# A change to a kernel

A Trainium2 kernel in Tile. Each change is traced through the code before it is run; then its result is given, and at the end why.

## The inputs

From the reference program:

~~~python
D_MODEL = 1024
BATCH = 1
SEQ = 512
DEPTH = 2
GRID_W = 64
CTX_LEN = 256
N_EVEN = (DEPTH + 1) // 2
N_ODD = DEPTH // 2
MIX_W = D_MODEL
EPS = 1e-6
DA_HEADS = 4
DA_V_DIM = (MIX_W // 2) // DA_HEADS
DA_QK_DIM = DA_V_DIM // 2
DA_QK_W = DA_HEADS * 2 * DA_QK_DIM
DA_V_W = DA_HEADS * DA_V_DIM
Q_BLOCK = 128
ROPE_THETA = 10000.0
POOL_WINDOWS = (2, 4, 8, 16)
POOL_W = MIX_W // 2
POOL_GDIM = POOL_W // len(POOL_WINDOWS)
EV_IN_W = 2 * DA_QK_W + DA_V_W + POOL_W
HG_HEAD_DIM = 128
HG_HEADS = MIX_W // HG_HEAD_DIM
HG_CHUNK = 64
HG_IN_W = 5 * MIX_W
D_FF = 2816
CONV_W = 3
kernel_name = "hybrid_diffattn_pool_hgrn2_dit_block"
_drawn_inputs = setup_inputs
def setup_inputs(seed: int = 0) -> dict:
    key = jax.random.key(seed)
    ks = jax.random.split(key, 26)
    f32 = jnp.float32
    def nrm(k, shape, scale):
        return jax.random.normal(k, shape, f32) * scale
    D = D_MODEL
    return {
        "x": nrm(ks[0], (BATCH, SEQ, D), 1.0),
        "c": nrm(ks[1], (BATCH, D), 1.0),
        "ctx": nrm(ks[2], (BATCH, CTX_LEN, D), 1.0),
        "c_ctx": nrm(ks[3], (D,), 1.0),
        "w_mod": nrm(ks[4], (DEPTH, D, 6 * D), 0.5 * D ** -0.5),
        "b_mod": nrm(ks[5], (DEPTH, 6 * D), 0.02),
        "ev_w_in": nrm(ks[6], (N_EVEN, D, EV_IN_W), D ** -0.5),
        "ev_w_out": nrm(ks[7], (N_EVEN, DA_V_W + POOL_W, D), (DA_V_W + POOL_W) ** -0.5),
        "da_lq1": nrm(ks[8], (N_EVEN, DA_QK_DIM), 0.1),
        "da_lk1": nrm(ks[9], (N_EVEN, DA_QK_DIM), 0.1),
        "da_lq2": nrm(ks[10], (N_EVEN, DA_QK_DIM), 0.1),
        "da_lk2": nrm(ks[11], (N_EVEN, DA_QK_DIM), 0.1),
        "da_subln": 1.0 + nrm(ks[12], (N_EVEN, DA_V_W), 0.02),
        "pool_w": nrm(ks[13], (N_EVEN, len(POOL_WINDOWS), POOL_GDIM, POOL_GDIM), POOL_GDIM ** -0.5),
        "pool_scale": 1.0 + nrm(ks[14], (N_EVEN, POOL_W), 0.02),
        "hg_w_in": nrm(ks[15], (N_ODD, D, HG_IN_W), D ** -0.5),
        "hg_w_out": nrm(ks[16], (N_ODD, MIX_W, D), MIX_W ** -0.5),
        "hg_lb_logits": nrm(ks[17], (2, DEPTH, MIX_W), 0.5),
        "hg_norm": 1.0 + nrm(ks[18], (N_ODD, MIX_W), 0.02),
        "ffn_w_up": nrm(ks[19], (DEPTH, D, 2 * D_FF), D ** -0.5),
        "ffn_conv_w": nrm(ks[20], (DEPTH, CONV_W, 2 * D_FF), CONV_W ** -0.5),
        "ffn_conv_b": nrm(ks[21], (DEPTH, 2 * D_FF), 0.02),
        "ffn_w_down": nrm(ks[22], (DEPTH, D_FF, D), D_FF ** -0.5),
        "final_norm": 1.0 + nrm(ks[23], (D,), 0.02),
    }
def setup_inputs(seed=0):
    import zlib
    import numpy as np
    out = dict(_drawn_inputs(seed))
    spreads = {}
    factors = {'da_lq1': 5.851,
     'da_lk1': 64.0,
     'da_lq2': 64.0,
     'da_subln': 28.25,
     'pool_scale': 89.039,
     'hg_lb_logits': 7.671,
     'hg_norm': 151.909,
     'ffn_conv_b': 41.233,
     'final_norm': 25.593,
     'da_lk2': 8.0,
     'ctx': 4.205}
    for name, (base, spread) in spreads.items():
        noise = np.random.default_rng([zlib.crc32(name.encode()), seed]).standard_normal(out[name].shape)
        drawn = base * np.exp(spread * noise) if base else spread * noise
        out[name] = __import__('jax').numpy.asarray(drawn.astype(out[name].dtype))
    for name, factor in factors.items():
        out[name] = (out[name] * factor).astype(out[name].dtype)
    return out
~~~

## The kernel

This version passes the check below. Parts that the changes do not touch are left out, as marked.

~~~python
import math
from contextlib import ExitStack
import numpy as np
import concourse.bass as bass
import concourse.tile as tile
from concourse import mybir
from concourse.masks import make_identity
from concourse._compat import with_exitstack
F32 = mybir.dt.float32
F32R = mybir.dt.float32r
U32 = mybir.dt.uint32
I32 = mybir.dt.int32
# ... lines 13 to 15 left out
PSUM = bass.MemoryType.PSUM
P = 128
D = 1024
KT = D // P
NL = 512
NC = 256
NT = NL + NC
NU = NT + 24
# ... lines 24 to 31 left out
SEGS = ((0, NL), (NL, NC))
LAT = SEGS[:1]
HALF = ((0, NC), (NC, NC))
THIRD = HALF + SEGS[1:]
# ... lines 36 to 41 left out
def constants():
# ... lines 43 to 46 left out
    for p in range(P):
        axis, half, j = (p // 32) % 2, (p // 16) % 2, p % 16
# ... lines 49 to 51 left out
        if half == 0:
# ... lines 53 to 55 left out
    for g, w in enumerate(WINDOWS):
# ... lines 57 to 60 left out
    for n, m in enumerate(LEVELS[2:]):
# ... lines 62 to 66 left out
def run(units):
    for _, unit in units:
        unit()
def mix(units, more):
    total, part = sum(cost for cost, _ in units), sum(cost for cost, _ in more)
    out, more, a, b = [], list(more), 0, 0
    for cost, unit in units:
        out.append((cost, unit))
        a += cost
        while more and b * total < a * part:
            b += more[0][0]
            out.append(more.pop(0))
# ... lines 79 to 82 left out
        at = len(out)
# ... lines 84 to 89 left out
def weave(steps, n, units, power=1.0):
    total, done = sum(cost for cost, _ in units), 0
    units = hoist(units)
    for i in range(n):
        next(steps)
# ... lines 95 to 98 left out
class Net:
    def __init__(self, ctx, tc, a, dbg=None):
# ... lines 101 to 104 left out
        self.np = ctx.enter_context(tc.tile_pool(reuse_waits="tile", name="np", bufs=2))
        self.wp = ctx.enter_context(tc.tile_pool(reuse_waits="tile", name="wp", bufs=3))
# ... lines 107 to 110 left out
        self.auxtag = "aux"
        self.mstag = "pm"
        self.acc = {}
    def t(self, pool, shape, tag, dt=F32, **kw):
        self.n += 1
        return pool.tile(shape, dt, tag=tag, name=f"{tag}_{self.n}", **kw)
    def mm(self, out, lhsT, rhs, start, stop):
        return self.nc.tensor.matmul(out, lhsT=lhsT, rhs=rhs, start=start, stop=stop)
    def load_cols(self, src, c0):
        raw = self.t(self.wp, [P, KT, 256], "raw", bufs=2)
        self.nc.sync.dma_start(raw, src[:, c0:c0 + 256].rearrange("(k p) c -> p k c", p=P))
        return raw
    def load_rows(self, src, r0):
        raw = self.t(self.wp, [P, 2, D], "raw", bufs=2)
        self.nc.sync.dma_start(raw, src[r0:r0 + 256, :].rearrange("(k p) c -> p k c", p=P))
        return raw
    def split(self, view, pool=None, shape=None, tag="w", eng=None, tags=None, bufs=(None, None), follow=()):
        pool = pool or self.wp
        shape = shape or [P, KT, P]
        hi, lo = (self.t(pool, shape, x, F32R, bufs=n) for x, n in zip(tags or (tag + "h", tag + "l"), bufs))
        insts = (self.nc.scalar.activation(hi, view, AF.Copy),
                 (eng or self.nc.vector).tensor_tensor(lo, view, hi.bitcast(F32), op=ALU.subtract))
        for inst, prev in zip(insts, follow):
            self.after(inst, prev)
        return hi, lo
    def col_tiles(self, src, c0, raw=None):
        raw = raw or self.load_cols(src, c0)
        return [self.split(raw[:, :, j * P:(j + 1) * P]) for j in range(2)]
    def row_tiles(self, src, r0, **kw):
        raw = self.load_rows(src, r0)
        return [self.split(raw[:, j, :], shape=[P, D], **kw) for j in range(2)]
    def up(self, w, out, seg, ks=range(KT)):
        o, n = seg
        wh, wl = w
        for k in ks:
# ... lines 146 to 154 stand in the diff
        for i, ((wh, wl), (gh, gl)) in enumerate(zip(ws, gs)):
            if len(gh.shape) == 2:
                gh, gl = gh[:, o:o + n], gl[:, o:o + n]
            elif n < NL:
                gh, gl = gh[:, o // NC, :], gl[:, o // NC, :]
            self.mm(out, wh[:, c], gh, i == 0, False)
            self.mm(out, wh[:, c], gl, False, False)
            self.mm(out, wl[:, c], gh, False, i == len(ws) - 1)
    def xres(self, f, seg):
        o, n = seg
        return self.xl[:, f, o:o + n] if o < NL else self.xc[:, f, :]
    def residual(self, f, out, seg, gate):
        o, n = seg
        cond = 0 if o < NL else 1
        x = self.xres(f, seg)
        self.nc.vector.scalar_tensor_tensor(x, in0=out, scalar=gate[:, f, cond:cond + 1], in1=x,
                                            op0=ALU.mult, op1=ALU.add)
    def warm(self, n, prev=None):
# ... lines 173 to 181 stand in the diff
                nc.sync.dma_start(row, self.a["w_mod_t"][0, (2 * b + j) * P:(2 * b + j + 1) * P, :])
            raws = [self.t(pool, [P, 4, 256], "mraw", bufs=4) for _ in range(2)]
            for half in range(2):
# ... lines 185 to 213 stand in the diff
            last = self.mm(pm[:, 256 + 2 * j:258 + 2 * j], m[:, j * P:(j + 1) * P], self.sel, True, True)
        at = (l * 6 + v) * 8 + 2 * b
        nc.vector.scalar_tensor_tensor(
            self.modc[l, v][:, 2 * b:2 * b + 2, :], in0=pm[:, 256:260].rearrange("p (j c) -> p j c", c=2),
            scalar=1.0 if v in (1, 4) else 0.0, in1=self.colA[:, at:at + 2].unsqueeze(2).to_broadcast([P, 2, 2]),
            op0=ALU.add, op1=ALU.add)
        return last
    def mod_units(self, l, vs):
        raws = []
        def load(v, b):
            raws.append(self.load_cols(self.a["w_mod"][l], v * D + b * 256))
        def unit(v, b):
            if b == 0:
                self.modc[l, v] = self.t(self.cp, [P, KT, 2], f"mod{l}{v}")
            raw = raws.pop()
            self.mod_block(l, v, b, (raw[:, 0:4, :], raw[:, 4:8, :]), self.t(self.ps, [P, NL], "mm"))
        return [x for v in vs for b in range(4)
                for x in ((0.1, lambda v=v, b=b: load(v, b)), (0.8, lambda v=v, b=b: unit(v, b)))]
    def row_mod(self, l, v, f, row, conds):
        nc = self.nc
        if f == 0:
            self.modc[l, v] = self.t(self.cp, [P, KT, 2], f"mod{l}{v}")
        m = self.modc[l, v]
        for cond in range(conds):
            junk = self.t(self.np, [P, NL], "sq").bitcast(mybir.dt.bfloat16)
            nc.vector.scalar_tensor_tensor(junk, in0=row, scalar=1.0, in1=self.cb[:, cond, :], op0=ALU.mult, op1=ALU.mult,
                                           accum_out=m[:, f, cond:cond + 1])
        if f == KT - 1:
            bias = self.colA[:, (l * 6 + v) * 8:(l * 6 + v) * 8 + 8]
            for cond in range(conds):
                nc.vector.scalar_tensor_tensor(m[:, :, cond], in0=m[:, :, cond], scalar=1.0 if v in (1, 4) else 0.0,
                                               in1=bias, op0=ALU.add, op1=ALU.add)
    def row_units(self, l, vs):
        raws = []
        def load(v, f):
            raws.append(self.t(self.wp, [P, 2, D], "raw", bufs=2))
            r0 = (v * KT + f) * P
            self.nc.sync.dma_start(raws[-1], self.a["w_mod_t"][l, r0:r0 + 2 * P, :].rearrange("(k p) c -> p k c", p=P))
        def unit(v, f):
            self.row_mod(l, v, f, raws[-1][:, f % 2, :], 2)
        return [x for v in vs for f in range(0, KT, 2)
                for x in ((0.1, lambda v=v, f=f: load(v, f)), (0.1, lambda v=v, f=f: unit(v, f)), (0.1, lambda v=v, f=f: unit(v, f + 1)))]
    def mods(self, items, pool):
        raws, todo = [], [(l, v, f) for l, v in items for f in range(KT)]
        def load(n):
            while todo and len(raws) < n:
                l, v, f = todo.pop(0)
                raws.append((self.t(pool, [P, D], "mraw", bufs=3), l, v, f))
                r0 = (v * KT + f) * P
                self.nc.sync.dma_start(raws[-1][0], self.a["w_mod_t"][l, r0:r0 + P, :])
        load(2)
        yield
        while raws:
            load(3)
            row, l, v, f = raws.pop(0)
            self.row_mod(l, v, f, row, 1 if l == 1 and v > 1 else 2)
# ... lines 270 to 274 left out
    def drain(self):
        for _ in self.bg:
            pass
    def setup(self, sp):
        nc, a, cp = self.nc, self.a, self.cp
        self.ident = self.t(cp, [P, P], "ident")
        make_identity(nc, self.ident)
# ... lines 282 to 287 left out
        self.sel = self.t(self.xcp, [P, 2], "sel")
        nc.vector.tensor_reduce(self.sel, self.ident.rearrange("p (j c) -> p c j", c=32)[:, 0:2, :], axis=AX.X, op=ALU.add)
        self.xl = self.t(cp, [P, KT, NL], "xl")
        self.xc = self.t(self.xcp, [P, KT, NC], "xc")
        self.hh = self.t(cp, [P, KT, NT], "hh", F32R)
        self.hl = self.t(cp, [P, KT, NT], "hl", F32R)
        self.loaded = nc.scalar.preload_act_table_set("natural_log_exp_and_others")
        cc = self.t(sp, [P, 2, KT], "cc", bufs=1)
        nc.sync.dma_start(cc, a["cols"][:, 0:16].rearrange("p (c k) -> p c k", c=2))
        self.cols = self.t(cp, [P, 504], "cols")
        nc.scalar.dma_start(self.cols, a["cols"][:, 16:520])
        self.colA, self.colC = self.cols[:, 0:120], self.cols[:, 120:504]
        self.cs = self.t(self.xcp, [P, KT, 32], "cs")
        nc.vector.memset(self.cs, 0.0)
        e = self.t(sp, [P, 2, KT], "e", bufs=1)
        self.after(nc.scalar.activation(e, cc, AF.Exp, scale=-1.0), self.loaded)
        nc.vector.tensor_scalar(e, e, scalar1=1.0, scalar2=None, op0=ALU.add)
        nc.vector.reciprocal(e, e)
        nc.vector.tensor_tensor(self.cs[:, :, 0:2].rearrange("p k c -> p c k"), cc, e, op=ALU.mult)
        self.gain = self.t(cp, [P, 4], "gain")
        nc.vector.tensor_scalar(self.gain, self.colA[:, 96:100], scalar1=(1.0 - LINIT) * 0.5 ** 0.5, scalar2=None, op0=ALU.mult)
    def conv_col(self, l, tap, ft):
        i = (l * 3 + tap) * 44 + ft if tap < 3 else 264 + l * 44 + ft
        return self.colC[:, i:i + 1]
    def rstd(self, out, ms, scale, eps=None):
        self.after(self.nc.scalar.activation(out, ms, AF.Ln, scale=scale, bias=self.eps if eps is None else eps),
                   self.loaded)
        self.nc.scalar.activation(out, out, AF.Exp, scale=-0.5)
    def modulate(self, f, seg, l, v, r, xn):
        nc = self.nc
        o, n = seg
        cond = 0 if o < NL else 1
        sc = self.modc[l, v + 1][:, f, cond:cond + 1]
        sh = self.modc[l, v][:, f, cond:cond + 1]
        hh, hl = (x[:, f, o:o + n] for x in (self.hh, self.hl))
# ... lines 323 to 329 stand in the diff
        with ExitStack() as s:
            sp = s.enter_context(tc.tile_pool(reuse_waits="tile", name="sp", bufs=2))
            self.setup(sp)
            W, raws = a["ev_w_in"][0], {}
            def load_x(dst, src, f, n):
                nc.sync.dma_start(dst[:, f:f + n, :], src[f * P:(f + n) * P, :].rearrange("(k p) t -> p k t", p=P))
            for i in range(4):
                load_x(self.xl, a["x_t"], 2 * i, 2)
# ... lines 338 to 367 stand in the diff
                raw = raws[b][:, b % 2]
                for a0 in (1, 0):
                    nc.sync.dma_start(raw[:, :, a0, :], W[2 * b * P:2 * (b + 1) * P, 512 * a0:512 * a0 + 256].rearrange("(k p) c -> p k c", p=P))
# ... lines 371 to 406 stand in the diff
        for i, n in enumerate(("da_lq1", "da_lk1", "da_lq2", "da_lk2")):
            nc.sync.dma_start(pr[:, i, :], a[n].to_broadcast([P, 64]))
        pd = self.t(self.np, [P, 8, 64], "tmp")[:, :2, :]
        self.after(nc.vector.tensor_tensor(pd, pr[:, 0::2, :], pr[:, 1::2, :], op=ALU.mult), self.modulated)
        s = self.t(self.np, [P, 2], "sq")
        nc.vector.tensor_reduce(s, pd, axis=AX.X, op=ALU.add)
        e = self.t(self.np, [P, 2], "sq")
        self.after(nc.scalar.activation(e, s, AF.Exp), self.loaded)
        self.lam = self.t(pool, [P, 1], "lam")
        nc.vector.tensor_tensor(self.lam, e[:, 0:1], e[:, 1:2], op=ALU.subtract)
        nc.vector.tensor_scalar(self.lam, self.lam, scalar1=LINIT, scalar2=None, op0=ALU.add)
    def even_mixer(self):
        tc, nc, a = self.tc, self.nc, self.a
        with ExitStack() as s:
            kp = s.enter_context(tc.tile_pool(reuse_waits="tile", name="ev", bufs=1))
            tp = s.enter_context(tc.tile_pool(reuse_waits="tile", name="evt", bufs=2))
            self.kp, self.tmp = kp, tp
            self.mmbufs = 2
            self.c0 = self.t(kp, [P, N_C0], "c0")
            self.pw = self.t(kp, [P, 4, P], "pw")
            self.params_even(kp, tp)
            self.auxtag, self.mstag = "mm", "o"
            self.v = self.t(kp, [P, 6, 512], "v")
            W, Wo = a["ev_w_in"][0], a["ev_w_out"][0]
            q, k = {}, {}
            v0 = self.v_units(W, 0, self.load_cols(W, 1024))
            nc.sync.dma_start(self.c0, a["cst"][:, 0:N_C0])
            nc.sync.dma_start(self.pw, a["pool_w"][0].rearrange("g c d -> c g d"))
            for j in range(2):
                k[j] = self.t(tp, [P, NT], "k", bufs=2)
                nc.scalar.activation(k[j], self.k01[j][:, :NT], AF.Copy)
            for j in range(2):
                q[j] = self.t(tp, [P, NT], "q", bufs=4)
                nc.scalar.activation(q[j][:, :NL], self.q01[j], AF.Copy, scale=SC)
            self.psq_stack.close()
            self.pso = s.enter_context(tc.tile_pool(reuse_waits="tile", name="pso", bufs=2, space=PSUM))
            for j in range(2):
                out = self.t(self.ps, [P, NL], "mm")[:, :NC]
                self.up(self.wq[j], out, SEGS[1])
                nc.scalar.activation(q[j][:, NL:], out, AF.Copy, scale=SC)
            attn = self.attention(q, k)
            rows = self.row_units(0, (3, 4))
            run(mix(v0[:3], rows[:3]))
            for j in range(2):
                self.rope(k[j])
            run(mix(v0[3:5], rows[3:6]))
            self.rope(q[0])
            next(attn)
            run(v0[5:6] + rows[6:9])
            self.rope(q[1])
            run(v0[6:] + rows[9:12])
            ds, raws = {}, []
            pools = [self.pool_units(W, g, raws, ds) for g in range(4)]
# ... lines 460 to 463 left out
            weave(attn, 7, mix(mix(first, mods), rows[12:]))
            second = pools[0][0] + mix(pools[1][0][:3], pools[0][1]) + pools[1][0][3:] + mix(pools[2][0][:3], pools[1][1]) + pools[2][0][3:] + mix(pools[3][0][:3], pools[2][1]) + pools[3][0][3:] + mix(outs[:3], pools[3][1]) + outs[3:]
            quads = self.out_quads(Wo)
            cats = [(0.01, lambda h=h: self.to_cat(h, q[h], (0, NT))) for h in range(2)]
            weave(attn, 17, second + quads[:2] + quads[2:] + cats, 1.1)
            next(attn)
            last = self.out_units(Wo, 0, True)
            run(last[:3])
            next(attn)
            run(last[3:])
            self.todo = self.out_proj(a["ev_w_out"][0], 2, self.modc[0, 2], lambda seg: self.norm(seg, 0, 3), THIRD)
            self.tap("mix0")
    def to_cat(self, kt, y, seg):
        o, n = seg
        self.nc.scalar.activation(self.hh[:, kt, o:o + n], y, AF.Copy)
        self.nc.vector.tensor_tensor(self.hl[:, kt, o:o + n], y, self.hh[:, kt, o:o + n].bitcast(F32),
# ... lines 480 to 483 left out
    def acc_add(self, f, seg):
# ... lines 485 to 487 left out
        if f == 0:
            self.acc[o] = self.t(self.np, [P, 2, NC], "acc")
        acc = self.acc[o][:, i, :]
        x = self.xres(f, seg)
        if f < 2:
            nc.scalar.activation(acc, x, AF.Square)
            return
        sq = self.t(self.np, [P, NC], "sq2")
        nc.scalar.activation(sq, x, AF.Square)
        (nc.gpsimd if f in (3, 4, 5) else nc.vector).tensor_tensor(acc, acc, sq, op=ALU.add)
    def segmented(self, segs, body, then, first=3, rate=1, defer=False):
        todo = iter(())
        for seg in segs:
            for f in range(KT):
                body(f, seg)
                if f >= first:
                    for _ in range(1 if f == first else rate):
                        next(todo, None)
            for _ in todo:
# ... lines 507 to 511 left out
        for _ in todo:
            pass
    def norm(self, seg, l, v):
        o, n = seg
        ms = self.t(self.pso if self.mstag == "o" else self.ps, [P, NL], self.mstag, bufs=self.mmbufs if self.mstag == "mm" else 1)[:, :n]
        for i in range(2):
            self.mm(ms, self.ones, self.acc[o][:, i, :], i == 0, i == 1)
        r = self.acc[o][:, 0, :]
        self.rstd(r, ms, 1.0 / D)
        nc, cond = self.nc, 0 if o < NL else 1
        yield
        for f in range(KT):
            sc = self.modc[l, v + 1][:, f, cond:cond + 1]
            sh = self.modc[l, v][:, f, cond:cond + 1]
            hh, hl = (x[:, f, o:o + n] for x in (self.hh, self.hl))
            x = self.xres(f, seg)
            xn = self.t(self.np, [P, NL], "sq")[:, :n]
            nc.vector.scalar_tensor_tensor(xn, in0=x, scalar=sc, in1=r, op0=ALU.mult, op1=ALU.mult)
            nc.scalar.activation(hh, xn, AF.Identity, bias=sh)
            nc.vector.scalar_tensor_tensor(hl, in0=xn, scalar=sh, in1=hh.bitcast(F32), op0=ALU.add, op1=ALU.subtract)
            yield
    def ffn_pre(self, l):
        nc, Wu = self.nc, self.a["ffn_w_up"][l]
        ra, rg = self.load_cols(Wu, 0), self.load_cols(Wu, DFF)
        ws = []
        self.pre = (ra, rg, ws)
        for raw, j in ((ra, 0), (rg, 0), (ra, 1)):
            eng = nc.gpsimd if l and ws else nc.vector
            ws.append(self.split(raw[:, :, j * P:(j + 1) * P], eng=eng))
            yield
    def odd_pre(self):
        W = self.a["hg_w_in"][0]
        raw = self.load_cols(W, D)
        ws = [self.split(raw[:, 4 * i:4 * i + 4, :], shape=[P, 4, 256]) for i in range(2)]
        raw = self.load_cols(W, 2048)
        self.pre = (ws, raw, self.split(raw[:, :, 0:P]))
    def ffn(self, l, segs):
        tc, nc, a = self.tc, self.nc, self.a
        with ExitStack() as s:
            tp = s.enter_context(tc.tile_pool(reuse_waits="tile", name=f"ff{l}", bufs=2))
            ps = s.enter_context(tc.tile_pool(reuse_waits="tile", name=f"psf{l}", bufs=2, space=PSUM))
            self.tmp, self.ps = tp, ps
# ... lines 554 to 560 left out
            prev = None
            for c in range(FT // 2):
# ... lines 563 to 568 left out
                if prev is not None:
                    self.ffn_down(l, Wd, *prev, segs)
                prev = (c, gs)
            self.loaded = nc.scalar.preload_act_table_set("natural_log_exp_and_others")
            self.after(self.loaded, self.last_silu)
            if l == 0:
                self.todo = self.ffn_down(l, Wd, *prev, THIRD, lambda seg: self.norm(seg, 1, 0), self.odd_pre, True)
                self.drain()
            else:
                self.ffn_last(l, Wd, *prev)
            self.tap(f"ffn{l}")
    def ffn_down(self, l, Wd, c, gs, segs, then=None, pre=None, defer=False):
        ws = self.row_tiles(Wd, c * 256, **({"pool": self.tmp, "tag": "d", "bufs": (4, 4)} if l == 0 and c > 8 else {}))
        if pre:
            pre()
        def body(f, seg):
            out = self.t(self.ps, [P, NL], "mm", bufs=self.mmbufs)[:, :seg[1]]
# ... lines 586 to 591 left out
    def first_gated(self, l, segs):
        nt = segs[-1][0] + segs[-1][1]
        ra, rg, ws = self.pre
        ws = list(zip((0, FT, 1), ws))
        cs = {i: self.t(self.tmp, [P, nt], "cv", bufs=4) for i, _ in ws}
        for seg in segs:
            o, n = seg
            outs = [self.t(self.ps, [P, NL], "mm", bufs=self.mmbufs)[:, :n] for _ in ws]
            for p in range(0, n, NC):
                for (i, w), out in zip(ws, outs):
                    self.up(w, out[:, p:p + NC], (o + p, NC))
                    if l or i == 1:
                        for _ in self.todo:
                            pass
            for (i, _), out in zip(ws, outs):
                self.conv(l, i, cs[i], out, seg)
        gs = [self.gate(cs[0], cs[FT])]
        i, w = FT + 1, self.split(rg[:, :, P:2 * P])
        cs[i] = self.t(self.tmp, [P, nt], "cv", bufs=4)
        for seg in segs:
            out = self.t(self.ps, [P, NL], "mm", bufs=self.mmbufs)[:, :seg[1]]
            self.up(w, out, seg)
            self.conv(l, i, cs[i], out, seg)
        return gs + [self.gate(cs[1], cs[i])]
    def gated(self, l, ft, wa, wg, segs):
        nt = segs[-1][0] + segs[-1][1]
        ws = ((ft, wa), (FT + ft, wg))
        cs = [self.t(self.tmp, [P, nt], "cv", bufs=4) for _ in ws]
        for seg in segs:
            outs = [self.t(self.ps, [P, NL], "mm", bufs=self.mmbufs)[:, :seg[1]] for _ in ws]
            for (_, w), out in zip(ws, outs):
                self.up(w, out, seg)
            for (i, _), c, out in zip(ws, cs, outs):
                self.conv(l, i, c, out, seg)
        return self.gate(*cs)
    def conv(self, l, i, c, out, seg):
        o, n = seg
        self.nc.scalar.activation(c[:, o:o + n], out, AF.Identity, scale=self.conv_col(l, 1, i), bias=self.conv_col(l, 3, i))
        for d, s, tap in ((1, 0, 0), (0, 1, 2)):
            self.nc.vector.scalar_tensor_tensor(
                c[:, o + d:o + n - s], in0=out[:, s:n - d], scalar=self.conv_col(l, tap, i),
                in1=c[:, o + d:o + n - s], op0=ALU.mult, op1=ALU.add)
    def gate(self, ca, cg):
        self.last_silu = self.nc.scalar.activation(cg, cg, AF.Silu)
        self.nc.vector.tensor_tensor(ca, ca, cg, op=ALU.mult)
        return self.split(ca, self.tmp, list(ca.shape), "g", bufs=(4, 4))
    def ffn_last(self, l, Wd, c, gs):
        nc = self.nc
        ws = self.row_tiles(Wd, c * 256, pool=self.tmp, tag="d")
        ms = self.t(self.ps, [P, 4], "pm", bufs=1)
        r = self.t(self.tmp, [P, 4], "rf", bufs=1)
        outs, late = {}, []
        def square(f, h):
            self.acc_add(f, HALF[h])
            xs = self.t(self.tmp, [P, NC], "xs", bufs=6)
            nc.vector.tensor_scalar(xs, self.xres(f, HALF[h]), scalar1=self.colA[:, 112 + f:113 + f], scalar2=None, op0=ALU.mult)
            return f, h, xs
        def total(h, j):
            for i in range(2):
                acc = self.acc[h * NC][:, j, i * P:(i + 1) * P]
                self.mm(ms[:, 2 * h + i:2 * h + i + 1], acc, self.ones[:, 0:1], i + j == 0, i + j == 2)
        def turn(f, h, xs):
            if f == KT - 1:
                total(h, 0)
            for i in range(2):
                t, at = 2 * h + i, slice(i * P, (i + 1) * P)
                if f % 4 == 0:
                    outs[t, f // 4] = self.t(self.ps, [P, NL], "mm", bufs=self.mmbufs)
                nc.tensor.transpose(outs[t, f // 4][:, f % 4 * P:(f % 4 + 1) * P], in_=xs[:, at], identity=self.ident)
            if f == KT - 1:
                total(h, 1)
        def store(h):
            rh = r[:, 2 * h:2 * h + 2]
            self.rstd(rh, ms[:, 2 * h:2 * h + 2], 1.0 / D)
            yield
            for t in (2 * h, 2 * h + 1):
                y = self.t(self.tmp, [P, D], "yo", bufs=4)
                for i in range(2):
                    to = y[:, i * NL:(i + 1) * NL]
                    if h and i:
                        nc.vector.tensor_scalar(to, outs[t, i], scalar1=r[:, t:t + 1], scalar2=None, op0=ALU.mult)
# ... lines 673 to 677 left out
        for h in range(2):
            for f in range(KT):
                out = self.t(self.ps, [P, NL], "mm", bufs=self.mmbufs)[:, :NC]
                self.down(ws, gs, f, out, HALF[h])
                self.residual(f, out, HALF[h], self.modc[l, 5])
                late.append(square(f, h))
                if len(late) > 4:
                    turn(*late.pop(0))
# ... lines 686 to 688 left out
        for _ in todo:
            pass
        for x in late:
            turn(*x)
        for _ in store(1):
            pass
    def bounds(self):
# ... lines 696 to 703 left out
        nc.vector.tensor_tensor(m, e[:, :, 0, :], e[:, :, 1, :], op=ALU.add)
        nc.vector.reciprocal(m, m)
        self.lb = self.t(self.cp, [P, 2, 8], "lb")
        nc.vector.tensor_tensor(self.lb, e[:, :, 1, :], m, op=ALU.mult)
        self.oml = self.t(self.cp, [P, 2, 8], "oml")
        nc.vector.tensor_scalar(self.oml, self.lb, scalar1=-1.0, scalar2=1.0, op0=ALU.mult, op1=ALU.add)
        self.noml = self.t(self.cp, [P, 2, 8], "noml")
        nc.vector.tensor_scalar(self.noml, self.oml, scalar1=-1.0, scalar2=None, op0=ALU.mult)
    def odd_mixer(self):
        tc, nc, a = self.tc, self.nc, self.a
        with ExitStack() as s:
            kp = s.enter_context(tc.tile_pool(reuse_waits="tile", name="od", bufs=1))
            tp = s.enter_context(tc.tile_pool(reuse_waits="tile", name="odt", bufs=1))
            ps = s.enter_context(tc.tile_pool(reuse_waits="tile", name="ps2", bufs=2, space=PSUM))
            self.kp, self.tmp, self.ps = kp, tp, ps
            self.mstag, self.mmbufs, self.pso = "o", 3, ps
# ... lines 720 to 724 left out
            q, fs, V = {}, {}, {}
            vz = [self.odd_start(V, fs) if hp == 0 else self.hg_v(W, hp, V) + self.hg_z(W, hp, fs) for hp in range(4)]
            vz[0] += self.hg_z(W, 0, fs)
# ... lines 728 to 731 left out
            self.weave([self.hgrn(h, q, fs, V) for h in range(8)],
# ... lines 733 to 735 left out
            self.after(self.loaded, self.last_sigmoid)
            self.todo = self.odd_out(Wo, 3, lambda seg: self.norm(seg, 1, 3))
            for _ in self.pre_steps:
                pass
            self.tap("mix1")
    def weave(self, heads, fills):
        active = []
        for slot in range(8 * len(heads) + 8):
            if slot % 8 == 0 and slot < 8 * len(heads):
                active.append(heads[slot // 8])
            at = min(slot // 16, len(fills) - 1)
            if slot == 16 * at:
                units, total, done = hoist(fills[at]), sum(cost for cost, _ in fills[at]), 0
                first, last = slot, 16 * at + 16 if at + 1 < len(fills) else 8 * len(heads) + 8
            now = list(active)
            for i, head in enumerate(now):
                if next(head, None) is None:
                    active.remove(head)
                part = (slot + (i + 1) / len(now) - first) / (last - first)
# ... lines 755 to 759 left out
    def odd_out(self, Wo, hp, then=None):
        gs, ws = [], []
        def cat():
            if then:
                raw = self.load_rows(Wo, hp * 256)
                ws.append(self.split(raw[:, 0, :], shape=[P, D]))
                ws.append(self.split(raw[:, 1, :], self.tmp, [P, D], tags=("V", "q"), bufs=(2, 3)))
            for h in (2 * hp, 2 * hp + 1):
                i = 2 * (h % 4)
                ch, cl = (x[:, i:i + 2, NL:NT] for x in (self.hh, self.hl))
# ... lines 770 to 772 left out
                gs.append((ch, cl))
# ... lines 774 to 777 left out
        def body(f, seg):
            out = self.t(self.ps, [P, NL], "mm", bufs=3)[:, :seg[1]]
# ... lines 780 to 788 left out
        return [(0.01, cat)] + [(1, lambda f=f: body(f, LAT[0])) for f in range(KT)]
    def odd_start(self, V, fs):
        units = self.hg_v(None, 0, V)
        _, raw, w = self.pre
        units[0][1]()
        f = fs[0] = self.t(self.tmp, [P, 2, NT], "f", bufs=4)
        for i, seg in enumerate(THIRD):
# ... lines 796 to 798 left out
            if i != 1:
                out = self.t(self.ps, [P, NL], "mm", bufs=self.mmbufs)
            self.up(w, out[:, i % 2 * NC:(i % 2 + 1) * NC], seg)
            for _ in self.todo:
# ... lines 803 to 807 left out
    def hg_v(self, W, hp, V):
        ws, out = [], []
        def prep():
            if hp == 0:
                ws.extend(self.pre[0])
            else:
                raw = self.load_cols(W, D + hp * 256)
                ws.extend([self.split(raw[:, 4 * i:4 * i + 4, :], shape=[P, 4, 256]) for i in range(2)])
            V[hp] = self.t(self.tmp, [P, 6, 256], "V", bufs=2)
        def unit(t):
            i = t % 2
            if i == 0:
                out.append(self.t(self.ps, [P, NL], "mm", bufs=3))
# ... lines 821 to 824 left out
    def cols_units(self, W, c0, done, segs=LAT, raw=None, js=range(2)):
        ws, out, raws = {}, {}, [raw] if raw else []
        def prep(j):
            if not raws:
                raws.append(self.load_cols(W, c0))
            ws[j] = self.split(raws[0][:, :, j * P:(j + 1) * P])
        def unit(j, seg, half):
            if half == 0:
                out[seg] = self.t(self.ps, [P, NL], "mm", bufs=self.mmbufs)[:, :seg[1]]
            self.up(ws[j], out[seg], seg, range(4 * half, 4 * half + 4))
            if half:
                done(j, seg, out[seg])
        units = []
        for j in js:
            units.append((0, lambda j=j: prep(j)))
            units += [(seg[1] / NC, lambda j=j, seg=seg, half=half: unit(j, seg, half)) for seg in segs for half in range(2)]
        return units
    def silu(self, dst, out):
        sg = self.t(self.np, [P, NL], "sq")
        self.last_sigmoid = self.nc.scalar.activation(sg, out, AF.Sigmoid)
        self.nc.vector.tensor_tensor(dst, out, sg, op=ALU.mult)
    def hg_z(self, W, hp, fs):
        units = []
        for d in range(2):
            def done(j, seg, out, d=d):
                h = 2 * hp + j
                o, n = seg
                if h not in fs:
                    fs[h] = self.t(self.tmp, [P, 2, NT], "f", bufs=4)
                self.nc.scalar.activation(fs[h][:, d, o:o + n], out, AF.Sigmoid)
            more = (self.pre[1], (1,)) if hp + d == 0 else (None, range(2))
            units += self.cols_units(W, 2048 + d * 1024 + hp * 256, done, SEGS, *more)
# ... lines 857 to 863 left out
    def hg_g(self, W, hp):
        def done(j, seg, out):
# ... lines 866 to 869 left out
            else:
                g = self.t(self.np, [P, NL], "tmp")
                self.silu(g, out)
                self.nc.vector.tensor_tensor(self.ys[h], self.ys[h], g, op=ALU.mult)
        return self.cols_units(W, 4096 + hp * 256, done)
    def after(self, inst, prev):
        if prev is not None:
            self.tc.add_manual_dep(inst.ins, prev.ins.name, mybir.DependencyInfo(
                mybir.DependencyClass.NoSync, mybir.DependencyReason.DATA), reason="table set order")
# ... lines 879 to 881 left out
    def newton(self, r, x, tmp):
        nc = self.nc
        nc.vector.tensor_scalar(r.bitcast(I32), x.bitcast(I32), scalar1=1, scalar2=None, op0=ALU.logical_shift_right)
        nc.vector.tensor_scalar(r.bitcast(I32), r.bitcast(I32), scalar1=-1.0, scalar2=float(0x5f3759df),
                                op0=ALU.mult, op1=ALU.add)
        for _ in range(3):
            nc.vector.scalar_tensor_tensor(tmp, in0=x, scalar=-0.5, in1=r, op0=ALU.mult, op1=ALU.mult)
            nc.vector.tensor_tensor(tmp, tmp, r, op=ALU.mult)
            last = nc.vector.scalar_tensor_tensor(r, in0=tmp, scalar=1.5, in1=r, op0=ALU.add, op1=ALU.mult)
        return last
    def hgrn(self, h, qs, fs, Vs):
        nc, tmp, ps = self.nc, self.tmp, self.ps
        q, f, V = qs[h], fs[h], Vs[h // 2][:, :, h % 2 * P:(h % 2 + 1) * P]
        k = self.t(tmp, [P, 2, NT], "k", bufs=2)
        for d in range(2):
            oml, noml, lb = (x[:, d, h:h + 1] for x in (self.oml, self.noml, self.lb))
            nc.scalar.activation(k[:, d, :], f[:, d, :], AF.Identity, scale=noml, bias=oml)
            nc.vector.tensor_scalar(f[:, d, :], f[:, d, :], scalar1=oml, scalar2=lb, op0=ALU.mult, op1=ALU.add)
        kd = self.t(self.np, [P, NL], "tmp")
        nc.vector.tensor_tensor(kd, k[:, 0, :NL], k[:, 1, :NL], op=ALU.add)
        nc.vector.tensor_tensor(kd, kd, q[:, 1, :], op=ALU.mult)
        nc.vector.tensor_tensor(q[:, 0, :], q[:, 1, :], f[:, 1, :NL], op=ALU.mult)
        nc.vector.tensor_tensor(q[:, 1, :], q[:, 1, :], f[:, 0, :NL], op=ALU.mult)
        yield True
        w = self.t(ps, [P, 4, P], "lv")[:, :, :32]
# ... lines 907 to 910 left out
        A32 = self.t(tmp, [P, 4, 32], "D", bufs=2)
        nc.vector.tensor_tensor(A32, w, self.mask[:, 168:200].unsqueeze(1).to_broadcast([P, 4, 32]), op=ALU.mult)
        yield True
        for i, m in reversed(list(enumerate(LEVELS))):
            lv = self.t(ps, [P, 4, P], "lv")
            if m == 64:
                for c in range(4):
                    a, b = (slice(c * P + x, c * P + x + m) for x in (0, m))
# ... lines 919 to 922 left out
            elif m == 32:
# ... lines 924 to 929 left out
                A4, D4, L4 = A.rearrange("p c (b t) -> p c b t", b=4), A32.unsqueeze(2), lv.unsqueeze(2)
                full = [P, 4, 4, 32]
                nc.gpsimd.tensor_copy(A4, D4.to_broadcast(full))
                mask = self.mask[:, 160:164].bitcast(U32).unsqueeze(1).unsqueeze(3).to_broadcast(full)
                nc.vector.copy_predicated(A4, mask, L4.to_broadcast(full))
            else:
                lv = lv[:, :, :32]
                km = self.t(self.np, [P, NL], "acc")
# ... lines 938 to 946 left out
                mask = self.mask[:, (i - 2) * 32:(i - 1) * 32].bitcast(U32).unsqueeze(1).to_broadcast([P, 4, 32])
                nc.vector.copy_predicated(A32, mask, lv)
            x = self.view(k, 0, [(NT + m, 2), (2 * m, NT // (2 * m)), (1, m)])
            nc.vector.tensor_tensor(x, x, self.view(f, 2 * m - 1, [(NT - m, 2), (2 * m, NT // (2 * m)), (0, m)]),
# ... lines 951 to 958 left out
        tiles = [(d, c) for d in range(2) for c in order[d]]
        S = self.t(tmp, [P, 2, 4, P], "S")
        prev = None
        for b in range(0, 13, 4):
# ... lines 963 to 976 left out
            prev = tiles[b:b + 4]
# ... lines 978 to 993 left out
        for c in range(4):
            sq = self.t(self.np, [P, P], "sq2")
# ... lines 996 to 1021 left out
        raw = self.load_rows(W, kt * P)
        ws = [[], []]
# ... lines 1024 to 1038 left out
        ws = []
# ... lines 1040 to 1049 left out
        ws = {}
# ... lines 1051 to 1063 left out
    def qk_units(self, W, c0, blk, xs, raw=None, rope=False):
        tag, bufs = ("q", 4) if c0 == 0 else ("k", 2)
# ... lines 1066 to 1082 left out
    def v_units(self, W, blk, raw=None):
        ws, out = [], []
# ... lines 1085 to 1095 left out
    def tok_proj(self, ws, t, out):
        for k in range(KT):
            hh, hl = (h[:, k, t * P:(t + 1) * P] for h in (self.hh, self.hl))
            wh, wl = (w[:, k % 4, :] for w in ws[k // 4])
# ... lines 1100 to 1103 left out
    def pool_units(self, W, g, raws, ds):
        nc = self.nc
        us, ws = [], []
# ... lines 1107 to 1124 left out
        def add(step):
# ... lines 1126 to 1146 left out
        steps = [(0.01, start)] + [(0.01, lambda step=step: add(step)) for step in range(1, g + 1)] + [(0.01, finish)]
        return units, steps
    def pool_out(self, g, d):
        for seg in SEGS:
# ... lines 1151 to 1155 left out
    def scaled_cat(self, kt, y, seg, scale):
        o, n = seg
        hh, hl = (x[:, kt, o:o + n] for x in (self.hh, self.hl))
        self.nc.scalar.activation(hh, y, AF.Copy, scale=scale)
# ... lines 1160 to 1171 left out
    def attention(self, q, k):
        prev, fin = None, []
# ... lines 1174 to 1181 left out
        for h in range(HEADS):
            for o, n in SEGS:
                seg = {"h": h, "o": o, "n": n, "out": q[h]}
                for qt in range(n // P):
# ... lines 1186 to 1194 left out
                    prev = cur
# ... lines 1196 to 1217 left out
    def roots(self, fin):
        nc = self.nc
        for seg in fin:
            if "r" not in seg:
                ms, r, nw, ok = seg["st"]
# ... lines 1223 to 1227 left out
    def scores(self, t, st, m):
        nc = self.nc
        seg, qt = t["seg"], t["qt"]
# ... lines 1231 to 1234 left out
        sc = self.t(self.psa, [P, 1024], "sc")[:, :nk]
        qs = slice(seg["o"] + qt * P, seg["o"] + (qt + 1) * P)
        for c in range(0, nk, NL):
            w = min(NL, nk - c)
            ks = slice(k0 + c, k0 + c + w)
# ... lines 1240 to 1242 left out
        nc.vector.tensor_reduce(mx, sc, axis=AX.X, op=ALU.max, negate=True)
        p = self.t(self.tmp, [P, NU], "p", bufs=4)[:, :nk]
        nc.scalar.activation(p, sc, AF.Exp, bias=mx, accum_out=seg["sums"][:, qt, m:m + 1])
# ... lines 1246 to 1267 left out
    def values(self, t, fin):
        seg, qt = t["seg"], t["qt"]
# ... lines 1270 to 1273 left out
        acc, k0 = seg["acc"][:, qt, :], seg["o"] // P if seg["o"] else 0
        parts = [aT[:, c:c + P] for aT in t["aT"] for c in range(0, aT.shape[1], P)]
# ... lines 1276 to 1303 left out
def hybrid_kernel(ctx, tc, a, dbg=None):
    net = Net(ctx, tc, a, dbg)
    with tc.tile_pool(reuse_waits="tile", name="xcp", bufs=1) as net.xcp:
        with tc.tile_pool(reuse_waits="tile", name="psa", bufs=2, space=PSUM) as net.psa:
            with tc.tile_pool(reuse_waits="tile", name="psm", bufs=2, space=PSUM) as net.ps:
                net.psq_stack = ExitStack()
                net.psq = net.psq_stack.enter_context(tc.tile_pool(reuse_waits="tile", name="psq", bufs=2, space=PSUM))
# ... lines 1311 to 1338 left out
~~~

## The check

Each version is built for the chip and then run in the instruction-level simulator with its race detector on. The run must end, and the outputs must be finite and agree with the reference within bounds. A version can fail by a data race, a semaphore race, a deadlock, NaN or inf, wrong values, a read of memory that it has not written, or a refusal by the build. The simulator fills memory that was never written with NaN and refuses most reads of bytes that still belong to an earlier tile. Tile gives a tile its slot at its first write; tiles of one tag take their slots in the order in which the code first writes them, while other ready work may be reordered; a deadlock over slots is found when the kernel is built.

## Change 1, to the kernel above

~~~diff
--- before.py
+++ after.py
@@ -146,9 +146,10 @@
             hh, hl = self.hh[:, k, o:o + n], self.hl[:, k, o:o + n]
             self.mm(out, wh[:, k, :], hh, k == 0, False)
             self.mm(out, wh[:, k, :], hl, False, False)
-            self.mm(out, wl[:, k, :], hh, False, k == KT - 1)
+            last = self.mm(out, wl[:, k, :], hh, False, k == KT - 1)
         if ks[-1] == KT - 1:
             self.step()
+        return last
     def down(self, ws, gs, f, out, seg):
         o, n = seg
         c = slice(f * P, (f + 1) * P)
@@ -173,9 +174,16 @@
         out = self.t(self.ps, [P, NL], "mm")
         for i in range(n):
             self.after(self.nc.tensor.transpose(out[:, i % 4 * P:(i % 4 + 1) * P], in_=self.ident, identity=self.ident), prev)
-    def first_mods(self, pool, cb, modulate, project, late, weights, splits):
+    def first_mods(self, pool, cb, weights, late, splits, modulate, project, squares):
         nc = self.nc
         shift, scale = self.modc[0, 0], self.modc[0, 1] = [self.t(self.cp, [P, KT, 2], f"mod0{v}") for v in range(2)]
+        def row_sums(b, rows, cond):
+            for j, row in enumerate(rows):
+                junk = self.t(pool, [P, D], "junk", mybir.dt.bfloat16, bufs=1)
+                nc.vector.scalar_tensor_tensor(junk, in0=row, scalar=1.0, in1=cb[:, cond, :], op0=ALU.mult, op1=ALU.mult,
+                                               accum_out=shift[:, 2 * b + j, cond:cond + 1])
+            s = shift[:, 2 * b:2 * b + 2, cond]
+            nc.vector.tensor_tensor(s, s, self.colA[:, 2 * b:2 * b + 2], op=ALU.add)
         for b in range(4):
             rows = [self.t(pool, [P, D], "mrow", bufs=4) for _ in range(2)]
             for j, row in enumerate(rows):
@@ -185,29 +193,36 @@
                 r0, c0 = half * 4 * P, D + b * 256
                 nc.sync.dma_start(raws[half], self.a["w_mod"][0, r0:r0 + 4 * P, c0:c0 + 256].rearrange("(k p) c -> p k c", p=P))
             raw = weights(b)
+            if b == 1:
+                late()
+            row_sums(b, rows, 0)
+            last = project(b - 1, 0, 1) if b else None
+            last = self.mod_block(0, 1, b, raws, self.t(self.ps, [P, NL], "mm"), last)
             if b == 0:
-                late()
-            for j, row in enumerate(rows):
-                for cond in range(2):
-                    junk = self.t(pool, [P, D], "junk", mybir.dt.bfloat16, bufs=1)
-                    nc.vector.scalar_tensor_tensor(junk, in0=row, scalar=1.0, in1=cb[:, cond, :], op0=ALU.mult, op1=ALU.mult,
-                                                   accum_out=shift[:, 2 * b + j, cond:cond + 1])
-            s = shift[:, 2 * b:2 * b + 2, :]
-            nc.vector.tensor_tensor(s, s, self.colA[:, 2 * b:2 * b + 2].unsqueeze(2).to_broadcast([P, 2, 2]), op=ALU.add)
-            sel = self.mod_block(0, 1, b, raws, self.t(self.ps, [P, NL], "mm"))
-            if b == 0:
-                self.warm(14, sel)
-            modulate(b)
+                self.warm(14, last)
+            modulate(b, 0)
             splits(b, raw, 1)
             splits(b, raw, 0)
             if b:
-                project(b - 1)
-        project(3)
-    def mod_block(self, l, v, b, raws, pm):
+                project(b - 1, 0, 0)
+            row_sums(b, rows, 1)
+            if b == 1:
+                squares()
+                modulate(0, 1)
+            if b:
+                modulate(b, 1)
+            if b == 2:
+                project(0, 1, 1)
+            if b > 1:
+                project(b - 1, 1, 1)
+        project(3, 0, 1)
+        project(3, 0, 0)
+        project(3, 1, 1)
+    def mod_block(self, l, v, b, raws, pm, prev=None):
         nc = self.nc
         for half in range(2):
             for j in range(4):
-                self.mm(pm[32 * j:32 * j + 32, :256], self.cs[:, 4 * half + j, :], raws[half][:, j, :], half == 0, half == 1)
+                self.after(self.mm(pm[32 * j:32 * j + 32, :256], self.cs[:, 4 * half + j, :], raws[half][:, j, :], half == 0, half == 1), prev)
         m = self.t(self.np, [P, NC], "sq2")
         self.mcopy = nc.scalar.activation(m, pm[:, :256], AF.Copy)
         for j in range(2):
@@ -323,7 +338,7 @@
         first = nc.vector.scalar_tensor_tensor(xn, in0=self.xres(f, seg), scalar=sc, in1=r, op0=ALU.mult, op1=ALU.mult)
         if f == 0 and o == 0:
             self.xn0 = first
-        nc.scalar.activation(hh, xn, AF.Identity, bias=sh)
+        self.hhi = nc.scalar.activation(hh, xn, AF.Identity, bias=sh)
         return nc.vector.scalar_tensor_tensor(hl, in0=xn, scalar=sh, in1=hh.bitcast(F32), op0=ALU.add, op1=ALU.subtract)
     def first_norm(self):
         tc, nc, a = self.tc, self.nc, self.a
@@ -338,30 +353,30 @@
             cb = self.cb = self.t(self.xcp, [P, 2, D], "cb")
             bcs = []
             for cond in range(2):
-                bc = self.t(self.psa, [P, 1024], "sc")
+                bcs.append(self.t(self.psa, [P, 1024], "sc"))
                 for f in range(KT):
-                    self.mm(bc[:, f * P:(f + 1) * P], self.cs[:, f, cond:cond + 1].to_broadcast([P, P]), self.ident, True, True)
-                bcs.append(bc)
+                    self.mm(bcs[-1][:, f * P:(f + 1) * P], self.cs[:, f, cond:cond + 1].to_broadcast([P, P]), self.ident, True, True)
             self.warm(12)
-            mss = [self.t(self.psq, [P, NL], "q0", bufs=2) for _ in range(2)]
             accs, rs = [self.t(sp, [P, D], f"acc{i}", bufs=1) for i in range(2)], self.t(sp, [P, NT], "rs", bufs=1)
-            def squares(x, acc, steps, seg, planes, ms):
+            def squares(x, acc, steps, seg, planes, ms, prev):
                 o, n = seg
                 for i in range(steps):
                     sq = acc if i == 0 else self.t(sp, [P, D], "sqx", bufs=2)
                     self.squared = nc.scalar.activation(sq, x[:, planes * i:planes * (i + 1), :].rearrange("p k t -> p (k t)"), AF.Square)
+                    self.after(self.squared, prev)
                     if i:
-                        self.summed = nc.vector.tensor_tensor(acc, acc, sq, op=ALU.add)
+                        nc.vector.tensor_tensor(acc, acc, sq, op=ALU.add)
                 for i in range(planes):
                     self.mm(ms[:, :n], self.ones, acc[:, i * n:(i + 1) * n], i == 0, i == planes - 1)
                 self.rstd(rs[:, o:o + n], ms[:, :n], 1.0 / D)
-            squares(self.xl, accs[0], 4, SEGS[0], 2, mss[0])
+            squares(self.xl, accs[0], 4, SEGS[0], 2, self.t(self.psq, [P, NL], "q0", bufs=2), None)
             for cond in range(2):
                 self.after(nc.scalar.activation(cb[:, cond, :], bcs[cond], AF.Copy), self.squared)
             wk = [self.t(sp, [P, KT, 256], x, F32R, bufs=1) for x in ("wkh", "wkl")]
-            wq = [[self.t(self.wp, [P, KT, P], x, F32R) for x in ("wh", "wl")] for _ in range(2)]
-            ws = {(0, j): [x[:, :, j * P:(j + 1) * P] for x in wk] for j in range(2)}
-            ws.update({(1, j): wq[j] for j in range(2)})
+            self.wq = [[self.t(self.wp, [P, KT, P], x, F32R) for x in ("wh", "wl")] for _ in range(2)]
+            ws = [self.wq, [[x[:, :, j * P:(j + 1) * P] for x in wk] for j in range(2)]]
+            self.k01 = [self.t(self.psa, [P, 1024], "sc") for _ in range(2)]
+            self.q01 = [self.t(self.psq, [P, NL], "q0", bufs=2) for _ in range(2)]
             def weights(b):
                 if b % 2 == 0:
                     raws[b] = raws[b + 1] = self.t(self.wp, [P, 2, 2, 2, 256], "raw", bufs=2)
@@ -371,36 +386,26 @@
                 return raw
             def splits(b, raw, a0):
                 ks = slice(2 * b, 2 * b + 2)
-                parts = [([x[:, ks, :] for x in wq[j]], raw[:, :, 0, j * P:(j + 1) * P]) for j in range(2)]
+                parts = [([x[:, ks, :] for x in self.wq[j]], raw[:, :, 0, j * P:(j + 1) * P]) for j in range(2)]
                 for dst, src in [([x[:, ks, :] for x in wk], raw[:, :, 1, :])] if a0 else parts:
                     self.after(nc.scalar.activation(dst[0], src, AF.Copy), None if b else self.mcopy)
                     self.after(nc.vector.tensor_tensor(dst[1], src, dst[0].bitcast(F32), op=ALU.subtract), None if b else self.xn0)
-            self.k01 = [self.t(self.psa, [P, 1024], "sc") for _ in range(2)]
-            self.q01 = [self.t(self.psq, [P, NL], "q0", bufs=2) for _ in range(2)]
             def late():
                 for i in range(2):
                     load_x(self.xc, a["ctx_t"], 4 * i, 4)
-            def modulate(b):
-                fs = (2 * b, 2 * b + 1)
-                xn = [self.t(sp, [P, NT], "xn", bufs=3) for _ in fs]
-                for seg in SEGS:
-                    if b == 0 and seg[0]:
-                        squares(self.xc, accs[1], 2, seg, 4, mss[1])
-                    x = slice(seg[0], seg[0] + seg[1])
-                    for i, f in enumerate(fs):
-                        self.modulated = self.modulate(f, seg, 0, 0, rs[:, x], xn[i][:, x])
-            def project(b):
-                for i in range(2):
-                    for f in (2 * b, 2 * b + 1):
-                        for seg in SEGS:
-                            for j in range(2):
-                                o, n = seg
-                                if i == 0:
-                                    self.up(ws[i, j], self.k01[j][:, o:o + n], seg, (f,))
-                                elif o == 0:
-                                    self.up(ws[i, j], self.q01[j], seg, (f,))
-            self.first_mods(sp, cb, modulate, project, late, weights, splits)
-            self.wq = [ws[1, j] for j in range(2)]
+            def modulate(b, s):
+                o, n = SEGS[s]
+                for f in (2 * b, 2 * b + 1):
+                    xn = self.t(sp, [P, n], f"xn{s}", bufs=3)
+                    self.modulated = self.modulate(f, SEGS[s], 0, 0, rs[:, o:o + n], xn)
+            def project(b, s, a0):
+                o, n = SEGS[s]
+                for f in (2 * b, 2 * b + 1):
+                    for j in range(2):
+                        last = self.up(ws[a0][j], self.k01[j][:, o:o + n] if a0 else self.q01[j], SEGS[s], (f,))
+                return last
+            self.first_mods(sp, cb, weights, late, splits, modulate, project,
+                            lambda: squares(self.xc, accs[1], 2, SEGS[1], 4, self.t(self.ps, [P, NL], "mm"), self.hhi))
     def params_even(self, pool, tmp):
         nc, a = self.nc, self.a
         pr = self.t(self.np, [P, 8, 64], "tmp")[:, :4, :]
~~~

### Trace

1. The hunks, in order.
- `up` returns its last matmul.
- `first_mods` gets a new argument order and a helper `row_sums`. It touches `shift`, `junk` (bufs=1) and `colA`.
- The loop body is reordered: `late()` moves to b=1, and `modulate` and `project` are called per segment. It touches "mrow", "mraw", "raw", "mm", `k01`, `q01`, `hh`, `hl`.
- `mod_block` gets `prev`, a NoSync edge on its first eight matmuls.
- `modulate` records `self.hhi`.
- `first_norm`: `bcs` is rewritten, `mss` is removed, `squares` takes `prev`, `ws` becomes a list, and `k01`/`q01` are created earlier in the text.
- `modulate(b, s)` uses tags "xn0" [P,512] and "xn1" [P,256]. `project(b, s, a0)` is new. The context `ms` moves from "q0" to "mm".

2. Arguments. The call passes `sp, cb, weights, late, splits, modulate, project, lambda`, matching `pool, cb, weights, late, splits, modulate, project, squares`. `ws[0]` is `self.wq`, and `a0=0` targets `q01[j]`. `ws[1]` holds the `wk` slices, and `a0=1` targets `k01[j]`. `splits` with `a0=1` fills `wk`. The roles agree.

3. Calls per trip, with project written as (b, s, a0).
- b=0: row_sums(0,0), mod_block, warm, modulate(0,0), splits, row_sums(0,1).
- b=1: late, row_sums(1,0), project(0,0,1), mod_block, modulate(1,0), splits, project(0,0,0), row_sums(1,1), squares, modulate(0,1), modulate(1,1).
- b=2: project(1,0,1), modulate(2,0), project(1,0,0), modulate(2,1), project(0,1,1), project(1,1,1).
- b=3: project(2,0,1), modulate(3,0), project(2,0,0), modulate(3,1), project(2,1,1).
- Tail: (3,0,1), (3,0,0), (3,1,1).

Is a block skipped or repeated? Latent K, latent Q and context K each run blocks 0,1,2,3 once and in order, so f runs 0..7 for each.

4. Writers before reads.
- `shift[:, f, 0]`: row_sums(b,0) accumulates into it and adds the bias before modulate(b,0).
- `shift[:, f, 1]`: row_sums(0,1) runs at b=0, and row_sums(b,1) precedes modulate(b,1).
- The bias `colA[:, 2b:2b+2]` is added once per cond, on the [P,2] view `shift[:, 2b:2b+2, cond]`. The step of 2 lies in the free dimension, and both SBUF inputs start at partition 0.
- `modc[0,1]` for both conds comes from `mod_block` of the same b.
- `xc` is loaded by `late()` at the top of b=1 and first read by `squares()` later in b=1.
- `rs[:, 512:768]` is written in `squares()`, and the next line is `modulate(0, 1)`.
- `hh[:, f, 512:768]`: f=0..3 is written in b=1 and read in b=2. f=4,5 is written in b=2 and read in b=3. f=6,7 is written in b=3 and read in the tail.
- `wk`/`wq` planes 2b, 2b+1 come from splits(b), and project(b, ...) starts one trip later.
- `self.hhi` is set by modulate(1,0) in b=1, and the lambda reads it later in b=1.

Every read has its writer earlier in the code.

5. Accumulation groups. `k01[j]` is [P,1024] fp32, 4 KiB per partition, two banks. Latent columns 0:512 fill the first bank. Context columns 512:768 lie in the second. `q01[j]` is one bank each. `start` is `k == 0` on the first matmul only, and `stop` is `k == KT - 1` on the third. The Trainium skill, "PSUM — Partial Sum Buffer", states that a first matmul clears the written-bits of the whole bank holding its output, on the 32-partition quadrants it writes, and of that bank only. Does project(0,1,1) at b=2 break the open latent group? Its `start` falls on the second bank, so the bits of the first bank stay set. The second bank last held `bcs` data with bits set, and that `start` clears them before f=1 adds.

6. Tag "q0", bufs=2. Before the change the order was mss[0], mss[1], q01[0], q01[1]. Now it is the latent `ms`, q01[0], q01[1]. q01[0] takes the free slot at b=1. q01[1] needs the slot of `ms`, released by the `Ln` in `rstd`, ahead of the loop. The move was needed: with both `q01` tiles open from b=1, a context `ms` in "q0" would have had no slot. The lambda's `self.t(self.ps, [P, NL], "mm")` avoids that.

7. Tag "mm" in `psm`, bufs=2. First-write order: warm(12), pm0, warm(14), pm1, context `ms`, pm2, pm3.
- pm1 needs pm0 released. Its readers are `mcopy` and the vector op into `modc`, both in b=0.
- `ms` needs warm(14) finished.
- pm2 needs pm1, read in b=1.
- pm3 needs `ms`, read by `rstd` in b=1.

Each release depends only on earlier code. `ms[:, :256]` starts with `i == 0`, stops at `i == 3`, and only those columns are read.

8. Tag "sc", bufs=2. `k01[j]` is first written at project(0,0,1) and needs `bcs[j]` released. The copies into `cb` precede the loop, so both slots come free.

9. SBUF tags.
- "mrow" bufs=4: rows of trip b now live until row_sums(b,1) in the same trip. Trip b+2 reuses them, so the release is earlier code.
- "junk" bufs=1: a chain of vector writes, each tile written once.
- "raw" in `wp`: one tile at b=0 and one at b=2, two slots.
- "xn0"/"xn1": each tile is written whole and then read by the two following ops. Space is 3×2 KiB + 3×1 KiB = 9 KiB, equal to the former 3×768×4 B = 9 KiB.
- "wh"/"wl": `self.wq` holds two of three slots until `even_mixer` reads it.

10. Manual edges. `mod_block` at trip b waits on the last matmul of project(b-1,0,1), which is earlier code on TensorE. That matmul needs modulate(b-1,0) and splits(b-1), neither of which needs `mod_block` b. At b=0 `prev` is None and `after` returns. The context squares follow `hhi` from modulate(1,0), earlier code on ScalarE. That instruction needs `rs[:, :512]`, not the context part. All new edges point backward in code order, so no cycle forms with the slot waits of steps 6 to 9.

11. Neighbours on TensorE. The column-tiled matmuls `pm[32*j:32*j+32, :256]` now directly follow a write to `k01`, which is another tile in another pool and so another bank. No engine reads `k01` or `q01` before `even_mixer`, where the read follows `stop`.

12. Removed items. `self.summed` has no reader in the printed lines, and the left-out lines cannot be checked. `up` with a non-empty `ks` always binds `last`. `self.step()` fires at f=7: four K calls and two Q calls, six in both versions. The body of `step` is left out. `self.modulated` ends as modulate(3,1), f=7, the same instruction as before.

13. Weighing. No missing writer, slot cycle, shared bank or space growth was found. The riskiest new access is the late `start` of the context K group in `k01[j][:, 512:768]` while the latent group is open. The slice `self.k01[j][:, o:o + n]` with o=512 closes it by placing the group in the second bank. Next is the context `ms`, closed by its move to "mm". The version is expected to pass.

Verdict before the run: it passes the check (chance of passing: 88 in 100).

### Result

The version passed the check. It also gave the right result on a Trainium2 chip.

## Why change 1 passed

A near version deadlocked:

~~~text
DeadlockException: Deadlock detected!
Tile q0_20_147 (needed by I-321, InstMatmult from kernel.py::118) is waiting for a slot of tag 'q0' of pool 'psq' (bufs=2); all of that tag's slots are held by q0_35_175, q0_36_176.
Tile wh_116_672 (needed by I-674, InstActivation from kernel.py::131) is waiting for a slot of tag 'wh' of pool 'wp' (bufs=3); all of that tag's slots are held by wh_114_668, wh_29_169, wh_31_171.
Tile raw_130_774 (needed by I-775, InstDMACopy from kernel.py::266) is waiting for a slot of tag 'raw' of pool 'wp' (bufs=2); all of that tag's slots are held by raw_107_600, raw_119_701.
[cut]
~~~

From that version to this one:

~~~diff
--- before.py
+++ after.py
@@ -339,5 +339,5 @@
         if f == 0 and o == 0:
             self.xn0 = first
-        nc.scalar.activation(hh, xn, AF.Identity, bias=sh)
+        self.hhi = nc.scalar.activation(hh, xn, AF.Identity, bias=sh)
         return nc.vector.scalar_tensor_tensor(hl, in0=xn, scalar=sh, in1=hh.bitcast(F32), op0=ALU.add, op1=ALU.subtract)
     def first_norm(self):
@@ -358,5 +358,4 @@
                     self.mm(bcs[-1][:, f * P:(f + 1) * P], self.cs[:, f, cond:cond + 1].to_broadcast([P, P]), self.ident, True, True)
             self.warm(12)
-            mss = [self.t(self.psq, [P, NL], "q0", bufs=2) for _ in range(2)]
             accs, rs = [self.t(sp, [P, D], f"acc{i}", bufs=1) for i in range(2)], self.t(sp, [P, NT], "rs", bufs=1)
             def squares(x, acc, steps, seg, planes, ms, prev):
@@ -371,5 +370,5 @@
                     self.mm(ms[:, :n], self.ones, acc[:, i * n:(i + 1) * n], i == 0, i == planes - 1)
                 self.rstd(rs[:, o:o + n], ms[:, :n], 1.0 / D)
-            squares(self.xl, accs[0], 4, SEGS[0], 2, mss[0], None)
+            squares(self.xl, accs[0], 4, SEGS[0], 2, self.t(self.psq, [P, NL], "q0", bufs=2), None)
             for cond in range(2):
                 self.after(nc.scalar.activation(cb[:, cond, :], bcs[cond], AF.Copy), self.squared)
@@ -407,5 +406,5 @@
                 return last
             self.first_mods(sp, cb, weights, late, splits, modulate, project,
-                            lambda: squares(self.xc, accs[1], 2, SEGS[1], 4, mss[1], self.modulated))
+                            lambda: squares(self.xc, accs[1], 2, SEGS[1], 4, self.t(self.ps, [P, NL], "mm"), self.hhi))
     def params_even(self, pool, tmp):
         nc, a = self.nc, self.a
~~~

The weakest place was the PSUM tag "q0", which has `bufs=2`. The new order calls `project(b - 1, 0, 0)` ahead of `squares()` in trip b=1, so both `self.q01` tiles are first written before the context sum of squares. They stay held until `even_mixer` copies them, after block 3 has accumulated.

The rule comes from the check's statement on Tile: a tile gets its slot at its first write, in code order within a tag. The earlier `tile()` call for `mss` reserves nothing.

The near version kept `mss[1]` in "q0". Its message shows q0_20_147 needed by matmul I-321 while q0_35_175 and q0_36_176 hold both slots. The first number in a name is the count kept by `t`: counting the tiles that the code requests between `mss` and `self.q01` makes number 20 `mss[1]` and numbers 35 and 36 the `q01` pair, and it gives the two `self.wq` tiles the printed names wh_29 and wh_31. The copies that free the pair stand in `even_mixer`, later in the code than that matmul. The `q01` blocks read only latent columns of `hh`, and the message does not show which wait holds those copies back. The "wh" and "raw" waits likely follow from this stall.

`self.t(self.ps, [P, NL], "mm")` in the lambda closes it. There the tile waits for the `warm(14)` tile, which is earlier code.

In the original kernel `mss[1]` was safe: it was written at b=0 and released by `rstd` before `project(0)` at b=1.

The near version also used `self.modulated` in place of `self.hhi`. That edge points to earlier code and the message does not name it. Reverting it alone was not run.

The trace in hindsight. The forecast was right. Step 6 decided it: it counted three "q0" tiles for two slots and saw that a context `ms` there would find both `q01` tiles open. The near version's deadlock confirms that. Step 7 closed the move to "mm".

Step 12 rested on left-out lines, for readers of `self.summed` and the body of `step`. Step 11's "No engine reads `k01` or `q01` before `even_mixer`" also covers left-out lines. The pass settles these doubts. The correct result on the chip supports step 5's bank argument. Step 13 ranked the `k01` bank above the tag move, but the near run shows a failure only for the tag move.

To carry over. When a change reorders work so that long-lived PSUM accumulators open earlier, list each pool tag's tiles in first-write order and count the live ones against `bufs`. A short-lived tile first written after the accumulators fill the tag deadlocks if their release depends on it.
